# A change to a kernel

A Trainium2 kernel in raw Bass. Each change is traced through the code before it is run; then its result is given, and at the end why.

## The inputs

From the reference program:

~~~python
D_MODEL = 1024
BATCH = 1
SEQ = 256
DEPTH = 2
N_MIXERS = 2
N_A_LAYERS = (DEPTH + 1) // 2
N_B_LAYERS = DEPTH // 2
N_HEADS = 16
HEAD_DIM = 64
N_KV_HEADS = 4
GROUP = N_HEADS // N_KV_HEADS
IDX_HEADS = 8
IDX_DIM = 64
TOPK_MAX = 256
Q_BLOCK = 128
Q_W = N_HEADS * HEAD_DIM
KV_W = N_KV_HEADS * HEAD_DIM
IQ_W = IDX_HEADS * IDX_DIM
DSA_WIDTHS = (Q_W, KV_W, KV_W, IQ_W, IDX_DIM, IDX_HEADS)
DSA_IN = sum(DSA_WIDTHS)
DSA_SPLITS = tuple(int(s) for s in np.cumsum(DSA_WIDTHS)[:-1])
RWKV_HEAD = 64
RWKV_HEADS = D_MODEL // RWKV_HEAD
DECAY_LORA = 64
AAA_LORA = 64
GATE_LORA = 160
GN_EPS = 64e-5
D_FF = 2816
N_MOD = 9
RMS_EPS = 1e-6
kernel_name = "hybrid_dsa_rwkv7_macaron_adaln"
~~~

The reference program's inputs, by name, type and shape:

~~~text
x: float32 [1, 256, 1024]
c: float32 [1, 1024]
ada_w: float32 [2, 1024, 9216]
ada_b: float32 [2, 9216]
ffn_w_gu: float32 [2, 2, 1024, 5632]
ffn_w_down: float32 [2, 2, 2816, 1024]
dsa_w_in: float32 [1, 1024, 2120]
dsa_q_norm: float32 [1, 64]
dsa_k_norm: float32 [1, 64]
dsa_ik_norm: float32 [1, 64]
dsa_w_out: float32 [1, 1024, 1024]
rwkv_mu: float32 [1, 6, 1024]
rwkv_w_rkv: float32 [1, 3, 1024, 1024]
rwkv_w0: float32 [1, 1024]
rwkv_w1: float32 [1, 1024, 64]
rwkv_w2: float32 [1, 64, 1024]
rwkv_a0: float32 [1, 1024]
rwkv_a1: float32 [1, 1024, 64]
rwkv_a2: float32 [1, 64, 1024]
rwkv_g1: float32 [1, 1024, 160]
rwkv_g2: float32 [1, 160, 1024]
rwkv_k_k: float32 [1, 1024]
rwkv_k_a: float32 [1, 1024]
rwkv_r_k: float32 [1, 16, 64]
rwkv_ln_w: float32 [1, 1024]
rwkv_ln_b: float32 [1, 1024]
rwkv_w_out: float32 [1, 1024, 1024]
~~~

## The kernel

This version passes the check below. Parts that the changes do not touch are left out, as marked.

~~~python
from contextlib import ExitStack
import concourse.bass as bass
from concourse import mybir
P = 128
F32 = mybir.dt.float32
F32R = mybir.dt.float32r
BF16 = mybir.dt.bfloat16
ALU = mybir.AluOpType
ACT = mybir.ActivationFunctionType
AX = mybir.AxisListType
RMS_EPS = 1e-6
def trunk(nc, a, out):
    SEQ, D = a["x"].shape[1:]
    TT = SEQ // P
    KD = D // P
    FF = a["ffn_w_down"].shape[2]
    FB = 256
    NB = FF // FB
    HD = 64
    QH = a["dsa_w_out"].shape[1] // HD
    KVH = 4
# ... lines 22 to 33 left out
    HALF = 512
    NMOD = a["ada_w"].shape[2] // D
    HV = NMOD * D // HALF
    assert TT == 2 and KD == 8 and FF == NB * FB and NB == 11
    FFN_BLOCK0 = (0, 18, 29, 48)
    ADA_FRONT = 4
    FRONT = ((2, 0), (0, 2), (3, 1), (1, 3))
    FRONT_PIECES = (4, 2, 2, 4)
    ON_PE = 2
    ADA_FFN = ((4, 10), (17, 10), (27, 9), (36, 0))
    ADA_DSA = 14
    ctx = ExitStack()
    with ctx:
# ... lines 47 to 99 left out
        ada_raw = place("ada_raw", [P, 4, 2, HALF])
        ada_acc = place("ada_acc", [P, HALF])
        ada_bias = place("ada_bias", [P, HALF])
        spare_at = top["at"]
        front = place("front", [P, ADA_FRONT, KD, HALF], at=gu_hi_at)
        front_bias = place("front_bias", [P, ADA_FRONT, HALF], at=ada_at)
# ... lines 106 to 161 left out
        S = place("S", [P, KD, HD], at=r0 + 16384)
# ... lines 163 to 176 left out
        consts = sem("consts")
        c_in = sem("c_in")
# ... lines 179 to 183 left out
        ada_in = [sem(f"ada_in_{i}") for i in range(4)]
        bias_in = sem("bias_in")
        front_in = [[sem(f"front_in_{j}_{i}") for i in range(FRONT_PIECES[j])] for j in range(ADA_FRONT)]
        front_step = sem("front_step")
        ada_step = sem("ada_step")
        ada_sum = sem("ada_sum")
        mods_ready = sem("mods_ready")
# ... lines 191 to 196 left out
        d_done = [sem("d_done_0"), sem("d_done_1")]
# ... lines 198 to 305 left out
        ada_w = a["ada_w"].rearrange("l (k p) n -> l p k n", p=P)
# ... lines 307 to 310 left out
        GROUPS = [(0, "ik", None, 0), (1, "iq", 0, 0), (2, "iq", 1, 0), (3, "q", 0, 0), (6, "q", 0, 4), (7, "k", 0, 0),
# ... lines 312 to 319 left out
        def slice_of(f, b):
            v0 = ADA_FFN[f][0]
            if isinstance(b, int):
                return divmod(v0 + b, HV)
            layer = (v0 + 3) // HV
            return layer, b + (v0 - layer * HV)
        def run_blocks(eng, f, step):
            for first, count, loop in blocks_of(f):
                nv = ADA_FFN[f][1]
                if not loop:
                    for b in range(first, first + count):
                        step(b, b % 2, b < nv)
                else:
                    with eng.Fori(first, first + count - 1, 2) as b:
                        step(b, first % 2, first < nv)
                        step(b + 1, (first + 1) % 2, first < nv)
        def group_norm(eng, t, chained):
# ... lines 337 to 341 left out
            for d in range(2):
                ds = slice(d * HALF, (d + 1) * HALF)
                chained(eng.tensor_tensor(gn_sq[:], y_tok[:, t, ds], y_tok[:, t, ds], ALU.mult))
# ... lines 345 to 347 left out
        def group_scale(eng, t, chained):
# ... lines 349 to 353 left out
            vh = v_tok[:, t, :].rearrange("p (h c) -> p h c", c=HD)
            bonus = rstat[:, t * RH:(t + 1) * RH].unsqueeze(2).broadcast_to([P, RH, HD])
            chained(eng.tensor_tensor(vh, vh, bonus, ALU.mult))
            chained(eng.tensor_tensor(y, y, v_tok[:, t, :], ALU.add))
            for d in range(2):
                ds = slice(d * HALF, (d + 1) * HALF)
                eng.tensor_tensor(y_tok[:, t, ds], y_tok[:, t, ds], g_tok[:, t, ds], ALU.mult).then_inc(m_ready[t], 1)
        block = ctx.enter_context(nc.Block())
        @block.sync
        def _(sp):
            x = a["x"].rearrange("b (t p) d -> p (b t) d", p=P)
            sp.dma_start(ccol[:], a["c"].rearrange("b (k p) -> p (b k)", p=P)).then_inc(c_in, 16)
            sp.wait_ge(consts, 1)
            sp.dma_start(front_bias[0:1, :, :].rearrange("p v n -> p (v n)"), a["ada_b"][0:1, 0:ADA_FRONT * HALF]
                         ).then_inc(c_in, 16)
            def load_front(j):
                hv, slot = FRONT[j]
                n = KD // FRONT_PIECES[j]
                for i in range(FRONT_PIECES[j]):
                    sp.dma_start(front[:, slot, n * i:n * i + n, :],
                                 ada_w[0, :, n * i:n * i + n, hv * HALF:(hv + 1) * HALF]).then_inc(front_in[j][i], 16)
            load_front(0)
            sp.dma_start(h[:], x).then_inc(h_in, 16)
            load_front(1)
            load_front(2)
            def slot_free(n, i, first):
                if not first:
                    sp.wait_ge(split[i], n)
            def load_block(n, i, left, right, first=False):
                slot_free(n, i, first)
                dst = raw[:, i, :].rearrange("p (k g c) -> p k g c", k=4, g=2)
                sp.dma_start(dst[:, :, 0, :], left).then_inc(raw_in[i], 16)
                sp.dma_start(dst[:, :, 1, :], right).then_inc(raw_in[i], 16)
            def load_mixer_block(n, w, cols, buf=raw, free=False):
                width = cols.stop - cols.start
                for i in range(2):
                    slot_free(n, i, free)
                    dst = buf[:, i, 0:4 * width].rearrange("p (k c) -> p k c", k=4)
                    src = w.rearrange("(k p) c -> p k c", p=P)
                    for j in range(2):
                        sp.dma_start(dst[:, 2 * j:2 * j + 2, :], src[:, 4 * i + 2 * j:4 * i + 2 * j + 2, cols]
                                     ).then_inc(raw_in[i], 16)
            def dsa():
                for i, name in enumerate(("dsa_q_norm", "dsa_k_norm", "dsa_ik_norm")):
                    for e in range(2):
                        sp.dma_start(head_gain[e * HD:(e + 1) * HD, i:i + 1], a[name].rearrange("l c -> c l")
                                     ).then_inc(gains_in, 16)
                for i, (c0, width, _) in enumerate(DSA_IN):
                    load_mixer_block(DSA_BLOCK0 + i, a["dsa_w_in"][0], slice(c0, c0 + width))
                for i in range(2):
                    load_mixer_block(DSA_OUT0 + i, a["dsa_w_out"][0], slice(i * HALF, (i + 1) * HALF))
            def ffn(f):
                layer, j = divmod(f, 2)
                n0 = FFN_BLOCK0[f]
                def gate_up(b, n):
                    for i in range(2):
                        if f == 0 and isinstance(b, int) and b == 0 and i == 1:
                            load_front(3)
                        rows = ffn_gu[layer, j, :, 4 * i:4 * i + 4, :, bass.ds(b * FB, FB)]
                        load_block(n, i, rows[:, :, 0, :], rows[:, :, 1, :], isinstance(n, int) and n == 0)
                def step(b, odd, ada):
                    if isinstance(b, int) and b == 0:
                        gate_up(0, n0)
                    gate_up(b + 1, n0 + b + 1)
                    slot_free(f * (NB - 1) + b, 2, isinstance(b, int) and f * NB + b == 0)
                    sp.dma_start(raw[:, 2, :].rearrange("p (t d) -> p t d", t=2),
                                 ffn_dn[layer, j, :, bass.ds(b * 2, 2), :]).then_inc(raw_in[2], 16)
                run_blocks(sp, f, step)
                sp.wait_ge(ada_step, (sum(ADA_FFN[f]) - ADA_FRONT) * KD)
                if f:
                    sp.wait_ge(d_done[1], f * NB)
                sp.dma_start(last_raw[:], ffn_dn[layer, j, :, 2 * NB - 2:2 * NB, :]).then_inc(last_in, 16)
            def rwkv(q):
                for i in range(6):
                    sp.dma_start(mu[:, i, :], a["rwkv_mu"][0, i:i + 1, :].rearrange("o (k p) -> p (o k)", p=P)
                                 ).then_inc(rwkv_in, 16)
                for i, name in enumerate(("rwkv_w0", "rwkv_a0", "rwkv_k_k", "rwkv_k_a")):
                    sp.dma_start(cols[:, i, :], a[name].rearrange("o (k p) -> p (o k)", p=P)).then_inc(rwkv_in, 16)
                r_k = a["rwkv_r_k"].rearrange("o (k e) c -> (o e c) k", e=2)
                sp.dma_start(cols[:, 4, :], r_k).then_inc(rwkv_in, 16)
                load_mixer_block(V_BLOCK, a["rwkv_w_rkv"][0, 2], slice(0, HALF))
                sp.wait_ge(ada_step, (36 - ADA_FRONT) * KD)
                sp.wait_ge(d_done[1], 3 * NB)
                for name, dst in (("rwkv_w1", w1), ("rwkv_a1", a1), ("rwkv_g1", g1)):
                    sp.dma_start(dst[:], a[name][0].rearrange("(k p) n -> p k n", p=P)).then_inc(lora1_in, 16)
                sp.wait_ge(uT_ready, 4)
                sp.dma_start(wa2[0:WA, :], a["rwkv_w2"][0]).then_inc(lora2_in, 16)
                sp.dma_start(wa2[WA:2 * WA, :], a["rwkv_a2"][0]).then_inc(lora2_in, 16)
                sp.dma_start(g2[:, 0, :], a["rwkv_g2"][0, 0:P, :]).then_inc(lora2_in, 16)
                sp.dma_start(g2[0:GL - P, 1, :], a["rwkv_g2"][0, P:GL, :]).then_inc(lora2_in, 16)
                load_mixer_block(V_BLOCK + 1, a["rwkv_w_rkv"][0, 2], slice(HALF, D))
                for j in range(2):
                    for i in range(2):
                        load_mixer_block(R_BLOCK + 2 * j + i, a["rwkv_w_rkv"][0, j], slice(i * HALF, (i + 1) * HALF))
                blocks = [(t, c) for t in range(TT) for c in range(4)]
                def dram_block(i, t, c):
                    rows = slice((4 * t + c) * RH, (4 * t + c + 1) * RH)
                    return inv_dram[i][rows, :].rearrange("h (s u) -> s h u", s=CH)
                def sbuf_block(t, c):
                    return inv[c * CH:(c + 1) * CH, t, :, c * CH:(c + 1) * CH]
                sp.wait_ge(ba_out, 8)
                for t, c in blocks:
                    sp.dma_start(dram_block(0, t, c), sbuf_block(t, c)).then_inc(inv_saved, 16)
                sp.wait_ge(inv_saved, 16 * len(blocks))
                sp.wait_ge(tok_out, 12)
                sp.dma_start(inv_in[:].rearrange("p s u -> p (s u)"), inv_dram[0]).then_inc(inv_loaded, 16)
                sp.wait_ge(inv_made, 1)
                sp.dma_start(inv_dram[1], inv_out[:].rearrange("p s u -> p (s u)")).then_inc(inv_stored, 16)
                sp.wait_ge(inv_stored, 16)
# ... lines 463 to 472 left out
            ffn(0)
            dsa()
            ffn(1)
            ffn(2)
            rwkv(4)
            ffn(3)
            out_rows = out.rearrange("b (t p) d -> p (b t) d", p=P)
            for i in range(4):
                t, d = divmod(i, 2)
                sp.wait_ge(h_ready, 4 * 5 + i + 1)
                sp.dma_start(out_rows[:, t, d * HALF:(d + 1) * HALF], h[:, t, d * HALF:(d + 1) * HALF]
                             ).then_inc(stored, 16)
            sp.wait_ge(stored, 4 * 16)
        @block.gpsimd
        def _(pool):
            nc.gpsimd.memset(front_bias[:], 0.0).then_inc(consts, 1)
            nc.gpsimd.memset(stat[:, 8:9], RMS_EPS).then_inc(consts, 1)
            nc.gpsimd.memset(ident[:], 0.0).then_inc(consts, 1)
            nc.gpsimd.memset(ones[:], 1.0).then_inc(consts, 1)
            nc.gpsimd.memset(ada_bias[:], 0.0).then_inc(consts, 1)
            pool.wait_ge(consts, 5)
            nc.gpsimd.affine_select(out=ident[:], in_=ident[:], compare_op=ALU.not_equal, fill=1.0, base=0,
                                    pattern=[[-1, P]], channel_multiplier=1).then_inc(consts, 1)
            def causal(made, counts, buf, fill, masked):
                for t in range(TT):
                    pool.wait_ge(made, counts[t])
                    own = buf[:, t, t * P:(t + 1) * P]
                    nc.gpsimd.affine_select(out=own, in_=own, compare_op=ALU.is_ge, fill=fill, base=0,
                                            pattern=[[-1, P]], channel_multiplier=1).then_inc(masked, 1)
            nc.gpsimd.memset(masks[:], 1.0).then_inc(masks_made, 1)
            nc.gpsimd.memset(block_ones[:], 1.0).then_inc(masks_made, 1)
            made = {"masks": 2}
            def select(view, base, pattern, multiplier):
                pool.wait_ge(masks_made, made["masks"])
                nc.gpsimd.affine_select(out=view, in_=view, compare_op=ALU.is_ge, fill=0.0, base=base, pattern=pattern,
                                        channel_multiplier=multiplier).then_inc(masks_made, 1)
                made["masks"] += 1
            for i in range(2):
                view = masks[:, i, :].rearrange("p (c u) -> p c u", u=CH)
                select(view, 0, [[-CH, 4], [0, CH]], 1)
                select(view, CH - 1, [[CH, 4], [0, CH]], -1)
                select(view, i - 1, [[CH, 4], [1, CH]], -1)
# ... lines 515 to 522 stand in the diff
                ins = nc.gpsimd.tensor_scalar(gain[:, k, :], aT[:, k, :], cols[:, 3, k:k + 1], cols[:, 5, k:k + 1],
                                              ALU.mult, ALU.add)
            ins.then_inc(gain_ready, 1)
            pool.wait_ge(gain_ready, 1)
            for half in range(2):
                ks = slice(4 * half, 4 * half + 4)
                pool.wait_ge(rc_out, 6 + 2 * half)
                nc.gpsimd.tensor_tensor(kTc[:, ks, :], kTc[:, ks, :], gain[:, ks, :], ALU.mult).then_inc(kt_ready, 1)
                pool.wait_ge(kt_ready, half + 1)
                nc.gpsimd.tensor_tensor(gain[:, ks, :], rT[:, ks, :], kTc[:, ks, :], ALU.mult).then_inc(rk_ready, 1)
            pool.wait_ge(decay_out, 3)
            pool.wait_ge(g_ready[1], RWKV_OUT0)
            nc.gpsimd.tensor_tensor(kdT[:], kTc[:], cum[:], ALU.mult).then_inc(kd_ready, 1)
            for g in range(TT * RH // 4):
                t, h0 = divmod(4 * g, RH)
                pool.wait_ge(pairs_raw, 4 * g + 4)
                for i in range(3):
                    view = pairs[t][:, h0:h0 + 4, i, :]
                    mask = masks[:, i % 2 ^ 1, :].unsqueeze(1).broadcast_to([P, 4, P])
                    ins = nc.gpsimd.tensor_tensor(view, view, mask, ALU.mult)
                ins.then_inc(pairs_out, 1)
            steps = {"gn": 0}
            def chained(ins):
                steps["gn"] += 1
                ins.then_inc(gn_step, 1)
                pool.wait_ge(gn_step, steps["gn"])
            pool.wait_ge(rstd_ready, 1)
            pool.wait_ge(ln_in, 2 * 16)
            pool.wait_ge(bonus_out, 1)
            pool.wait_ge(g_out, 4)
            group_scale(nc.gpsimd, 0, chained)
        @block.tensor
        def _(pe):
            def ada_total(v, spread):
                pe.wait_ge(ada_step, (v - ADA_FRONT) * KD + KD)
                nc.tensor.matmul(spread[:], ones[:], ada_acc[:], start=True, stop=True).then_inc(ada_sum, 1)
            def front_products(j):
                spread = TB[j % 2]
                if j >= 2:
                    pe.wait_ge(mods_ready, j - 1)
# ... lines 563 to 621 left out
            def turn_hidden(ub, half, first=False):
                pe.wait_ge(hid_ready[half], ub + 1)
                if not first:
# ... lines 625 to 628 left out
            def down_last(f, half):
                pe.wait_ge(hT_ready[half], f * NB + NB)
                if half == 0:
                    pe.wait_ge(last_ready, f + 1)
                for d in range(2):
# ... lines 634 to 637 left out
                    mm.then_inc((d_first if d == 0 else d_done)[half], 1)
            def down(f, ub, half, start):
# ... lines 640 to 647 left out
                mm.then_inc(d_done[half], 1)
            def ffn(f, q):
# ... lines 650 to 657 left out
                v0, nv = ADA_FFN[f]
                def step(b, odd, ada):
                    ub, par = f * NB + b, (n0 + odd) % 2
                    peeled = isinstance(b, int)
                    if not (peeled and b == 0):
                        pe.wait_ge(hid_ready[0], ub)
                    if not (peeled and n0 + b == 0):
                        gate_up(n0 + b, par, 0)
                    if not (peeled and b == 0):
                        turn_hidden(ub - 1, 1, peeled and ub == 1)
                        if nv and not (peeled and b > nv):
                            pe.wait_ge(hT_ready[0], ub)
                            ada_total(v0 + b - 1, TB[0])
                        down(f, ub - 1, 0, peeled and b == 1)
                        pe.wait_ge(hid_ready[1], ub)
                    elif f:
                        turn_tile(q, 1)
                        pe.wait_ge(xT_ready, turned + 4)
                    if not (peeled and n0 + b == 0):
                        gate_up(n0 + b, par, 1)
                    if nv and not (peeled and (b == 0 or b > nv)):
                        pe.wait_ge(mods_ready, v0 + b)
                    turn_hidden(ub, 0, peeled and ub == 0)
                    if not (peeled and b == 0):
                        down(f, ub - 1, 1, peeled and b == 1)
                run_blocks(pe, f, step)
                last = f * NB + NB - 1
                n, par = n0 + NB - 1, (n0 + NB - 1) % 2
# ... lines 686 to 688 left out
                if nv == NB - 1:
                    pe.wait_ge(hT_ready[0], last)
                    ada_total(v0 + nv - 1, TB[0])
                down(f, last - 1, 0, False)
                if nv == NB - 1:
                    pe.wait_ge(mods_ready, v0 + nv)
# ... lines 695 to 703 left out
            def dsa(q):
                for i, (_, width, _) in enumerate(DSA_IN):
# ... lines 706 to 714 left out
                    if i in (1, 2, 3):
                        ada_total(ADA_DSA - 1 + i, TB[i % 2])
                def turn_group(g):
                    b, what, t, first = GROUPS[g]
# ... lines 719 to 724 left out
                    else:
# ... lines 726 to 730 left out
                        tiles = [z[:, t, c0 + (first + j) * P:c0 + (first + j + 1) * P] for j in range(4)]
                    if b >= 6:
                        pe.wait_ge(mods_ready, ADA_DSA + 3)
# ... lines 734 to 773 left out
            def attend(hh):
# ... lines 775 to 778 left out
                v0 = V0 + hh // (QH // KVH) * HD
                out_rows = bank[6 + j % 2][e * HD:(e + 1) * HD, :]
                nc.tensor.matmul(out_rows[:, 0:SEQ], z[:, 0, v0:v0 + HD], probsT[:, hh % 2, 0:SEQ],
                                 start=True, stop=False, skip_group_check=True)
                nc.tensor.matmul(out_rows[:, P:SEQ], z[:, 1, v0:v0 + HD], probsT[:, hh % 2, SEQ:SEQ + P],
                                 start=False, stop=True, skip_group_check=True).then_inc(o_ready, 1)
            def rwkv(q):
# ... lines 786 to 808 left out
                for t in range(TT):
                    ts = slice(t * P, (t + 1) * P)
                    for d in range(2):
                        ds = slice(d * HALF, (d + 1) * HALF)
                        nc.tensor.matmul(acc[t][d][:], hid_g[:, 0, ts], g2[:, 0, ds], start=True, stop=False)
                        mm = nc.tensor.matmul(acc[t][d][:], hid_g[0:GL - P, 1, ts], g2[0:GL - P, 1, ds],
# ... lines 815 to 947 left out
                        mm.then_inc(u_mm, 1)
                    if c == 4:
                        pe.wait_ge(ys_out, 2)
                    for e in range(2):
                        hr = slice(e * HD, (e + 1) * HD)
                        for j in range(KD):
                            mm = nc.tensor.matmul(bank[4 + e][rows, j * HD:(j + 1) * HD],
                                                  AR[hr, j, t, 1, cc * CH:(cc + 1) * CH], S[hr, j, :],
                                                  start=True, stop=True, tile_position=(e * HD, cc * CH))
                    mm.then_inc(ys_ready, 1)
                    pe.wait_ge(u_ready, 2 * c + 2)
                    if c < NC - 1:
                        state_update(c, 1, U, bank[2]).then_inc(s_mm, 1)
                    if c < NC - 2:
                        pe.wait_ge(kv_out, c + 1)
                        state_update(c + 1, 2, v_tok, bank[3]).then_inc(kv_mm, 1)
                    if c in (4, 5):
                        outputs(0, range(8 * (c - 4), 8 * (c - 3)))
                pe.wait_ge(y_sum, 2)
                outputs(1, range(RH))
                for i in range(4):
                    t, d = divmod(i, 2)
                    pe.wait_ge(m_ready[t], d + 1)
                    for k in range(4):
                        mm = nc.tensor.transpose(bank[i][:, k * P:(k + 1) * P],
                                                 y_tok[:, t, (4 * d + k) * P:(4 * d + k + 1) * P], ident[:])
                    mm.then_inc(m_turned, 1)
                pe.wait_ge(m_split, 4)
                mixer_out(q, RWKV_OUT0)
            pe.wait_ge(consts, 6)
            pe.wait_ge(c_ready, 2)
            for j in range(3):
                front_products(j)
                front_total(j)
            ffn(0, 0)
            dsa(1)
            ffn(1, 2)
            ffn(2, 3)
            rwkv(4)
# ... lines 987 to 1003 stand in the diff
            def round_block(n, par, first=False, width=HALF, buf=raw, free=False, halves=range(2)):
                if not (first or free):
                    act.wait_ge(g_ready[1], n - 1)
                for i in halves:
                    act.wait_ge(raw_in[i], 32 * n + 32)
                    nc.scalar.copy(gu_hi[:, par, 4 * i:4 * i + 4, 0:width],
                                   buf[:, i, 0:4 * width].rearrange("p (k c) -> p k c", k=4)).then_inc(hi_ready[i], 1)
            def round_last(f):
                act.wait_ge(last_in, 16 * f + 16)
                nc.scalar.copy(last_hi[:], last_raw[:]).then_inc(last_hi_ready, 1)
            def round_down(f, ub, first):
                if not first:
                    act.wait_ge(d_done[1], ub)
                act.wait_ge(raw_in[2], 16 * (ub - f) + 16)
                nc.scalar.copy(dn_hi[:], raw[:, 2, :].rearrange("p (t d) -> p t d", t=2)
                               ).then_inc(hi_ready[2], 1)
            def silu(n, ub, half, first=False):
                act.wait_ge(g_ready[half], n + 1)
                if not first:
                    act.wait_ge(t_ready[half], ub)
                nc.scalar.activation(hid[:, half, :], G[half][:, 0:FB], ACT.Silu).then_inc(silu_done[half], 1)
            def round_hidden(ub, half, first=False):
                act.wait_ge(t_ready[half], ub + 1)
                if not first:
                    act.wait_ge(d_done[half], ub)
                nc.scalar.copy(hT_hi[:, half], TB[half][:, 0:2 * P].rearrange("p (t c) -> p t c", t=2)
                               ).then_inc(hT_hi_ready[half], 1)
            def turned_x(i):
                act.wait_ge(xn_turned, i + 1)
                d, t = divmod(i, 2)
                nc.scalar.copy(xT_hi[:, 4 * d:4 * d + 4, t * P:(t + 1) * P],
                               bank[4 + i][:].rearrange("p (k c) -> p k c", k=4)).then_inc(xT_hi_ready, 1)
            def squares_of_h(q):
                act.wait_ge(h_in, 16)
                for t in range(TT):
                    if q:
                        act.wait_ge(h_ready, 4 * q if t else 4 * q - (1 if q in (2, 5) else 2))
                    if t:
                        act.wait_ge(half_square, t)
                    nc.scalar.activation(junk[:], h[:, t, :], ACT.Square,
                                         accum_out=stat[:, t:t + 1]).then_inc(half_square, 1)
            def root_table():
                nc.scalar.activation(stat[:, 9:10], stat[:, 8:9], ACT.Sqrt)
            def deviation(q, t):
                for d in range(2):
                    act.wait_ge(h_ready, 4 * (q - 1) + 2 * t + d + 1)
                    act.wait_ge(half_square, 4 * q - 2 + 2 * t + d)
                    nc.scalar.activation(junk[:, d * HALF:(d + 1) * HALF], h[:, t, d * HALF:(d + 1) * HALF], ACT.Square,
                                         accum_out=stat[:, 10 + 2 * t + d:11 + 2 * t + d]).then_inc(half_square, 1)
                act.wait_ge(tile_var, 2 * q + t)
                nc.scalar.activation(stat[:, 4 + t:5 + t], stat[:, 2 + t:3 + t], ACT.Sqrt, bias=stat[:, 8:9], scale=1.0 / D
                                     ).then_inc(tile_root, 1)
            def turned_tile(q, t, plain=False):
                for d in range(2):
                    act.wait_ge(xn_turned, 4 * q + 2 * t + d + 1)
                    src = bank[2 * t + d][:].rearrange("p (k c) -> p k c", k=4)
                    part = (slice(None), slice(4 * d, 4 * d + 4), slice(t * P, (t + 1) * P))
                    if plain:
                        nc.scalar.copy(uT[part], src).then_inc(uT_ready, 1)
                    else:
                        nc.scalar.copy(xT_hi[part], src).then_inc(xT_hi_ready, 1)
            def dsa(q):
                def round_in(i):
                    n = DSA_BLOCK0 + i
# ... lines 1068 to 1075 stand in the diff
                        act.wait_ge(g_ready[half], DSA_BLOCK0 + i + 1)
                        nc.scalar.copy(dst(half), G[half][:, 0:width]).then_inc(z_out[half], 1)
                    if i < len(DSA_IN) - 1:
# ... lines 1079 to 1086 stand in the diff
                            r = dstat[:, roots[0]:roots[1]]
                            act.wait_ge(mean_ready, i)
                            nc.scalar.activation(r, r, ACT.Sqrt).then_inc(mean_root, 1)
                act.wait_ge(gains_in, 6 * 16)
                for g, (b, what, t, first) in enumerate(GROUPS):
                    act.wait_ge(group_turned, g + 1)
                    gain = {"q": 0, "k": 1, "ik": 2, "iq": None}[what]
                    src = bank[b][:].rearrange("p (j c) -> p j c", j=4)
                    if what == "ik":
                        dst, src = ikT[:], bank[b][:, 0:SEQ]
                    elif what == "q":
                        dst = qT[:, first:first + 4, t * P:(t + 1) * P]
                    else:
                        dst = (kT if what == "k" else iqT)[:, :, t * P:(t + 1) * P]
                    if gain is None:
                        nc.scalar.copy(dst, src).then_inc(group_out, 1)
                    else:
                        nc.scalar.activation(dst, src, ACT.Copy, scale=head_gain[:, gain:gain + 1]).then_inc(group_out, 1)
                for i, (b, _, _) in enumerate(SCORES):
                    act.wait_ge(scores_ready, i + 1)
                    act.wait_ge(k_normed, TT)
                    if i >= 2:
                        act.wait_ge(relu_used, i - 1)
                    nc.scalar.activation(relu[:, i % 2, :], bank[b][:], ACT.Relu).then_inc(relu_ready, 1)
                for i in range(2 * QH + 1):
                    if i < 2 * QH:
                        t = i % 2
                        act.wait_ge(max_ready, i + 1)
                        nc.scalar.activation(probs[:, i % 4, 0:(t + 1) * P], probs[:, i % 4, 0:(t + 1) * P], ACT.Exp,
                                             bias=dstat[:, 8 + i % 4:9 + i % 4],
                                             accum_out=dstat[:, 12 + i % 4:13 + i % 4]).then_inc(exp_ready, 1)
                    if i >= 4 and i % 2 == 0:
                        turned_probs(i // 2 - 2)
                for hh in range(QH - 1, QH):
                    turned_probs(hh)
                act.wait_ge(oT_out, QH // 2)
                for i in range(2):
                    ks = slice(4 * i, 4 * i + 4)
                    nc.scalar.copy(xT_hi[:, ks, :], oT[i]).then_inc(oT_hi_ready, 1)
# ... lines 1126 to 1220 left out
                    for d in range(2):
                        act.wait_ge(x1_ready, 2 * t + d + 1)
                        nc.scalar.copy(U[:, t, d * HALF:(d + 1) * HALF], bank[b0 + d][:]).then_inc(x1_out, 1)
                for t, (b0, b1) in enumerate(((6, 2), (4, 0))):
                    for d in range(2):
                        act.wait_ge(u0_ready, 2 * t + d + 1)
                        nc.scalar.copy(U0[:, t, d * HALF:(d + 1) * HALF], bank[b0 + d][:]).then_inc(u0_out, 1)
                    for d in range(2):
                        act.wait_ge(wt_ready, 2 * t + d + 1)
                        nc.scalar.copy(WT[:, 4 * d:4 * d + 4, t * P:(t + 1) * P],
                                       bank[b1 + d][:].rearrange("p (k c) -> p k c", k=4)).then_inc(wt_out, 1)
                for t in range(TT):
                    updates_out([(1, 2, 3), (4, 5, 6)][t])
                    act.wait_ge(ys_ready, 4 * t + 4)
                    for e in range(2):
                        nc.scalar.copy(y_tok[:, t, :].rearrange("p (j e c) -> p j e c", e=2, c=HD)[:, :, e, :],
                                       bank[4 + e][:].rearrange("p (j c) -> p j c", c=HD)).then_inc(ys_out, 1)
                round_block(RWKV_OUT0, 0, buf=out_raw, free=True)
                act.wait_ge(gn_var, 1)
                nc.scalar.activation(rstat[:, 64:64 + RH], rstat[:, 32:32 + RH], ACT.Sqrt).then_inc(gn_root, 1)
                act.wait_ge(yg_ready, 4)
                act.wait_ge(gn_var, 2)
                nc.scalar.activation(rstat[:, 64 + RH:64 + 2 * RH], rstat[:, 32 + RH:32 + 2 * RH], ACT.Sqrt
                                     ).then_inc(gn_root, 1)
                round_block(RWKV_OUT0 + 1, 1, free=True)
                for i in range(4):
                    act.wait_ge(m_turned, i + 1)
                    t, d = divmod(i, 2)
                    nc.scalar.copy(xT_hi[:, 4 * d:4 * d + 4, t * P:(t + 1) * P],
                                   bank[i][:].rearrange("p (k c) -> p k c", k=4)).then_inc(m_hi, 1)
                root_table()
                deviation(q + 1, 0)
                turned_tile(q + 1, 0)
            def ffn(f, q):
                n0 = FFN_BLOCK0[f]
                v0, nv = ADA_FFN[f]
                if f in (1, 3):
                    act.wait_ge(g_ready[0], n0)
                    round_block(n0, n0 % 2, free=True)
# ... lines 1260 to 1267 stand in the diff
                    if not (peeled and b == 0):
# ... lines 1269 to 1276 stand in the diff
                        round_hidden(ub - 1, 1, peeled and ub == 1)
                        if nv and not (peeled and b > nv):
                            copy_mods(v0 + b - 1, slice_of(f, b - 1)[1], TB[0])
                run_blocks(act, f, step)
                last, n = f * NB + NB - 1, n0 + NB - 1
                follows = f in (0, 1, 2)
                width = DSA_SMALL if f == 0 else HALF
                silu(n - 1, last - 1, 1)
                round_hidden(last - 1, 0)
                round_down(f, last - 1, False)
                round_last(f)
                if follows:
                    round_block(n + 1, (n + 1) % 2, width=width, halves=range(0, 1))
                silu(n, last, 0)
                round_hidden(last - 1, 1)
                if nv == NB - 1:
                    copy_mods(v0 + nv - 1, slice_of(f, nv - 1)[1], TB[0])
                if follows:
                    round_block(n + 1, (n + 1) % 2, width=width, halves=range(1, 2))
                round_hidden(last, 0)
                if follows:
                    root_table()
                    deviation(q + 1, 0)
                silu(n, last, 1)
                if follows:
                    turned_tile(q + 1, 0, plain=f == 2)
                round_hidden(last, 1)
                if follows:
                    root_table()
            act.wait_ge(c_in, 2 * 16)
            nc.scalar.activation(cact[:], ccol[:], ACT.Silu).then_inc(c_ready, 1)
            nc.scalar.activation(c_wide[:], ccol[:, 0:ON_PE].unsqueeze(2).broadcast_to([P, ON_PE, P]), ACT.Silu
                                 ).then_inc(c_ready, 1)
            act.wait_ge(consts, 6)
            copy_mods(0, FRONT[0][0], TB[0])
            squares_of_h(0)
            act.wait_ge(tile_var, 1)
            nc.scalar.activation(stat[:, 4:6], stat[:, 2:4], ACT.Sqrt).then_inc(tile_root, 1)
            copy_mods(1, FRONT[1][0], TB[1])
# ... lines 1316 to 1323 left out
            ffn(0, 0)
            dsa(1)
            ffn(1, 2)
            ffn(2, 3)
            rwkv(4)
            ffn(3, 5)
        @block.vector
        def _(dve):
            count = {"step": 0, "root": 0}
            def chain(ins):
                count["step"] += 1
                ins.then_inc(dve_step, 1)
                dve.wait_ge(dve_step, count["step"])
            def ada_products(v):
                u = v - ADA_FRONT
                dve.wait_ge(bias_in, 16 * u + 16)
                dve.wait_ge(ada_sum, v)
                for k in range(KD):
                    if k % 2 == 0:
                        dve.wait_ge(ada_in[k // 2], 16 * u + 16)
                    if k:
                        dve.wait_ge(ada_step, u * KD + k)
                    nc.vector.scalar_tensor_tensor(out=ada_acc[:], in0=ada_raw[:, k // 2, k % 2, :],
                                                   scalar=cact[:, k:k + 1], in1=ada_acc[:] if k else ada_bias[:],
                                                   op0=ALU.mult, op1=ALU.add).then_inc(ada_step, 1)
            def front_products(j):
                if j >= 2:
                    dve.wait_ge(ada_sum, j - 1)
                hv, slot = FRONT[j]
                total = front_acc[j % 2]
                for k in range(ON_PE, KD):
# ... lines 1355 to 1358 left out
                    nc.vector.scalar_tensor_tensor(out=total, in0=front[:, slot, k, :], scalar=cact[:, k:k + 1],
                                                   in1=total if k > ON_PE else front_bias[:, hv, :],
# ... lines 1361 to 1375 left out
            def first_modulate():
# ... lines 1377 to 1385 left out
                dve.wait_ge(mods_ready, 2)
# ... lines 1387 to 1392 left out
                dve.wait_ge(mods_ready, 4)
# ... lines 1394 to 1420 left out
            def scaled(q, t, scale):
                for d in range(2):
# ... lines 1423 to 1427 left out
                    count["step"] += 1
# ... lines 1429 to 1443 left out
            def residual(q, t, gate, last):
                for d in range(2):
                    if d:
                        dve.wait_ge(d_done[t], last + 1)
                    else:
                        dve.wait_ge(d_first[t], last // NB + 1)
# ... lines 1450 to 1463 left out
            def rwkv(q):
# ... lines 1465 to 1565 left out
                def outputs_in(t):
                    for d in range(2):
                        ds = slice(d * HALF, (d + 1) * HALF)
                        dve.wait_ge(yg_ready, 2 * t + d + 1)
                        dve.wait_ge(ys_out, 2 * t + 2)
                        nc.vector.tensor_tensor(y_tok[:, t, ds], y_tok[:, t, ds], bank[6 + d][:], ALU.add
# ... lines 1572 to 1628 left out
            def ffn(f, q):
# ... lines 1630 to 1637 left out
                v0, nv = ADA_FFN[f]
                def step(b, odd, ada):
                    ub, n = f * NB + b, n0 + b
                    peeled = isinstance(b, int)
                    if not (peeled and b == 0):
                        times_up(ub - 1, 1)
                        rest_of_hidden(ub - 1, 0)
                        rest_of_down(f, ub - 1)
                    rest_of_block(n + 1, (n0 + odd + 1) % 2)
                    times_up(ub, 0)
                    if not (peeled and b == 0):
                        rest_of_hidden(ub - 1, 1)
                    if ada:
                        ada_products(v0 + b)
                run_blocks(dve, f, step)
                last, n = f * NB + NB - 1, n0 + NB - 1
# ... lines 1654 to 1666 left out
                dve.wait_ge(mods_ready, (14, 27, 36, 36)[f])
# ... lines 1668 to 1693 left out
            def dsa(q):
# ... lines 1695 to 1704 left out
                for i in range(3):
                    rest_in(i + 1)
                    ada_products(ADA_DSA + i)
# ... lines 1708 to 1797 left out
            ffn(0, 0)
            dsa(1)
            ffn(1, 2)
            ffn(2, 3)
            rwkv(4)
            ffn(3, 5)
_INS = ['x', 'c', 'ada_w', 'ada_b', 'ffn_w_gu', 'ffn_w_down', 'dsa_w_in', 'dsa_q_norm', 'dsa_k_norm', 'dsa_ik_norm',
# ... lines 1805 to 1822 left out
~~~

## The check

Each version is built for the chip and then run in the instruction-level simulator with its race detector on. The run must end, and the outputs must be finite and agree with the reference within bounds. A version can fail by a data race, a semaphore race, a deadlock, NaN or inf, wrong values, a read of memory that it has not written, or a refusal by the build. The simulator fills memory that was never written with NaN and refuses most reads of bytes that still belong to an earlier tile. The race detector takes semaphore waits and drains, with what follows from them, as order. Queue order serves between TensorE's matmuls and transposes, except in the row-tile case below; on another engine it does not order a compute instruction's write after an earlier compute instruction's read, whatever the distance. It also counts as data races, when nothing orders them, two engines on one PSUM bank and 32-partition quadrant, reads included; two matmuls from different row tiles of one tiling mode into one bank and quadrant; and two Pool instructions in which different Q7 cores both read or both write the same 16 partitions, the cores being counted from each operand's start partition. A wait on an engine's compute instruction covers its earlier compute instructions. Most reads of SBUF or PSUM bytes last written under another tensor's name are refused, padding included.

## Change 1, to the kernel above

~~~diff
--- before.py
+++ after.py
@@ -515,8 +515,33 @@
             view = block_ones[:].rearrange("p (e c) -> p e c", e=2)
             select(view, 0, [[-HD, 2], [0, HD]], 1)
             select(view, HD - 1, [[HD, 2], [0, HD]], -1)
+            def load_ada(v, layer, hv, first=False):
+                done = (v - ADA_FRONT) * KD
+                if not first:
+                    pool.wait_ge(ada_step, done - KD + 1)
+                pool.dma_start(ada_bias[0:1, :], a["ada_b"][layer:layer + 1, bass.ds(hv * HALF, HALF)]
+                              ).then_inc(bias_in, 16)
+                for i in range(4):
+                    if not first:
+                        pool.wait_ge(ada_step, done + 2 * i - 6)
+                    pool.dma_start(ada_raw[:, i], ada_w[layer, :, 2 * i:2 * i + 2, bass.ds(hv * HALF, HALF)]
+                                  ).then_inc(ada_in[i], 16)
+            def ffn(f):
+                v0 = ADA_FFN[f][0]
+                if f == 2:
+                    pool.wait_ge(d_done[1], f * NB)
+                def step(b, odd, ada):
+                    if ada:
+                        load_ada(v0 + b, *slice_of(f, b), isinstance(b, int) and v0 + b == ADA_FRONT)
+                run_blocks(pool, f, step)
+            ffn(0)
+            pool.wait_ge(d_done[1], NB)
+            for i in range(3):
+                load_ada(ADA_DSA + i, 0, ADA_DSA + i)
             causal(relu_used, (2, 6), score, NEG, score_masked)
             causal(offset_ready, (1, 2), offset, HIDDEN, offset_masked)
+            ffn(1)
+            ffn(2)
             pool.wait_ge(reads_ready, 1)
             pool.wait_ge(wa_out, 2 * KD)
             for k in range(KD):
@@ -987,17 +1012,6 @@
             ffn(3, 5)
         @block.scalar
         def _(act):
-            def load_ada(v, layer, hv, first=False):
-                done = (v - ADA_FRONT) * KD
-                if not first:
-                    act.wait_ge(ada_step, done - KD + 1)
-                act.dma_start(ada_bias[0:1, :], a["ada_b"][layer:layer + 1, bass.ds(hv * HALF, HALF)]
-                              ).then_inc(bias_in, 16)
-                for i in range(4):
-                    if not first:
-                        act.wait_ge(ada_step, done + 2 * i - 6)
-                    act.dma_start(ada_raw[:, i], ada_w[layer, :, 2 * i:2 * i + 2, bass.ds(hv * HALF, HALF)]
-                                  ).then_inc(ada_in[i], 16)
             def copy_mods(v, hv, spread):
                 act.wait_ge(ada_sum, v + 1)
                 nc.scalar.copy(mods[:, bass.ds(hv, 1), :].rearrange("p a n -> p (a n)"), spread[:]).then_inc(mods_ready, 1)
@@ -1068,8 +1082,6 @@
                     round_block(n, n % 2, width=DSA_IN[i][1] if i < len(DSA_IN) else HALF)
                 deviation(q, 1)
                 turned_tile(q, 1)
-                act.wait_ge(d_done[1], NB)
-                load_ada(ADA_DSA, 0, ADA_DSA)
                 round_in(1)
                 for i, (_, width, dst) in enumerate(DSA_IN):
                     for half in range(TT):
@@ -1079,8 +1091,6 @@
                         round_in(i + 2)
                     if i in (1, 2, 3):
                         copy_mods(ADA_DSA - 1 + i, ADA_DSA - 1 + i, TB[i % 2])
-                    if i in (0, 1):
-                        load_ada(ADA_DSA + 1 + i, 0, ADA_DSA + 1 + i)
                     if i:
                         roots = {1: (0, 2), 2: (16, 16 + 2 * QH), 3: (4, 4 + 2 * KVH)}.get(i)
                         if roots:
@@ -1260,8 +1270,6 @@
                 if f:
                     deviation(q, 1)
                     turned_tile(q, 1)
-                if f == 2:
-                    act.wait_ge(d_done[1], f * NB)
                 def step(b, odd, ada):
                     ub, n = f * NB + b, n0 + b
                     peeled = isinstance(b, int)
@@ -1269,8 +1277,6 @@
                         silu(n - 1, ub - 1, 1, peeled and ub == 1)
                         round_hidden(ub - 1, 0, peeled and ub == 1)
                         round_down(f, ub - 1, peeled and ub == 1)
-                    if ada:
-                        load_ada(v0 + b, *slice_of(f, b), peeled and v0 + b == ADA_FRONT)
                     round_block(n + 1, (n0 + odd + 1) % 2, peeled and n == 0)
                     silu(n, ub, 0, peeled and ub == 0)
                     if not (peeled and b == 0):
~~~

### Trace

1. The hunks in diff order.
- Hunk 1, Pool: adds `load_ada`, `ffn(f)`, `ffn(0)`, a wait on `d_done[1]`, three loads for slices 14 to 16, then `ffn(1)` and `ffn(2)` after the two `causal` calls. It touches `ada_bias[0:1]`, `ada_raw[:, 0..3]`, `bias_in`, `ada_in[0..3]`, `ada_step` and `d_done[1]`.
- Hunk 2, Activation: removes the `load_ada` definition.
- Hunks 3 and 4, Activation `dsa`: remove `act.wait_ge(d_done[1], NB)` and the loads for 14, 15 and 16.
- Hunk 5, Activation `ffn`: removes the `f == 2` wait on `d_done[1]`.
- Hunk 6, Activation `step`: removes the per-block load.
- No PSUM bank, shape or space changes.

2. Operand legality on the new engine. `pool.dma_start(ada_raw[:, i], ...)` moves float32 from DRAM to SBUF. The Trainium skill's DMA page lists DMAs issued from GpSimd as a normal path (SWDGE), with completion increments of 16, all engines posting. There is no transpose and no PSUM operand. Source and destination share a dtype. Legal.

3. Semaphore counts. For v = 4, u = 0: DVE waits `bias_in` >= 16 and `ada_in[k // 2]` >= 16, and each gets one +16. For v = 5: done = 8, so the bias load waits `ada_step` >= 1 (k = 0 of slice 4 has read `ada_bias`), and piece i waits `ada_step` >= 8 + 2i - 6 = 2, 4, 6, 8, so both k of that piece are consumed. For v = 16: done = 96, bias waits 89, pieces wait 90 to 96. Each piece is loaded again only after DVE has waited on its previous count, so two DMAs in flight do not share a semaphore ambiguously. Closed by `pool.wait_ge(ada_step, done + 2 * i - 6)`.

4. Order of slices. `ADA_FFN` gives f = 0 slices 4 to 13, then 14 to 16, f = 1 slices 17 to 26, f = 2 slices 27 to 35. Pool calls them in that order, 32 in total, matching `(36 - ADA_FRONT)`. f = 3 has nv = 0 and needs no call.

5. Can Pool deadlock? `pool.wait_ge(d_done[1], NB)` needs ffn 0 to finish, and ffn 0 needs only slices 4 to 13, already issued. Slices 14 to 16 wait for `ada_step` 73 to 96, produced by ffn 0 and by `ada_products(ADA_DSA + i)` in the DVE `dsa`, where each wait needs only the previous slice. `causal` then waits on `relu_used`, later in the same mixer. ffn 1 loads follow `offset_ready`, with no mask left behind them that the DSA part needs. `pool.wait_ge(d_done[1], 22)` at f = 2 needs slices up to 26 only. No cycle appears in the printed lines.

6. The `last_raw` load on SP waits `ada_step` >= (14 - 4) * 8 = 80 for f = 0, which suggests that `last_raw` shares bytes with the ada staging. Does a slice 14 load overtake it? Pool still waits `d_done[1]` >= 11 before slice 14, and >= 22 before slice 27. The removed Activation waits are carried over for these two places.

7. What else sat before the first load on Activation? Before, slice 4's load had `first` true and no wait of its own, but the queue ahead of it held `act.wait_ge(c_in, 2 * 16)`, `act.wait_ge(consts, 6)`, `copy_mods(0, ...)` with `ada_sum` >= 1, `tile_var`, and `copy_mods(1, ...)` with `ada_sum` >= 2. Lines 1316 to 1323 are left out and may hold more.

8. What sits before it on Pool? Only memsets, `pool.wait_ge(consts, 5)`, the `affine_select` calls, and waits on `masks_made`. Every one is met by Pool's own instructions. Nothing on the Pool queue waits for `c_in`, `ada_sum`, `mods_ready` or any DVE semaphore before `ffn(0)`. In `ffn(0)` trip b = 0, v0 + b = 4 = `ADA_FRONT`, so `first` is true and all five DMAs go out without a wait.

9. Which bytes do they write? `ada_bias[0:1]` was zeroed by Pool's fifth constant memset, and `consts` >= 5 orders that. `ada_raw` is [P, 4, 2, 512] float32, 16384 bytes per partition, 4096 per piece. `front_bias` is [P, 4, 512] float32, 8192 bytes, placed `at=ada_at`. The line that sets `ada_at` is left out. It sits beside `gu_hi_at`, used for `front` as an overlay, and `front_bias` is likewise an overlay with an explicit address, so it reads as the base of the ada staging; then pieces 0 and 1 of `ada_raw` cover `front_bias` exactly.

10. Who uses `front_bias`? Pool zeroes it (ordered by `consts` >= 5). SP writes row 0 with `sp.dma_start(front_bias[0:1, :, :]..., a["ada_b"]...)`, which signals `c_in`. DVE reads `front_bias[:, hv, :]` as `in1` at k = `ON_PE` for each j = 0 to 3, with hv = 2, 0, 3, 1. For j = 2 DVE first waits `ada_sum` >= 1, and for j = 3 `ada_sum` >= 2, so those reads come well after the front weights arrive.

11. Is the SP write ordered before Pool's piece 0 or 1? SP waits `consts` >= 1 and issues its DMA; its completion raises `c_in`. Pool never waits on `c_in`. The Trainium skill's DMA page says nothing orders two DMAs except the completion semaphore, even on one queue, and here the issuers differ. So partition 0 of the shared bytes has two DMA writes with nothing between them.

12. Are the DVE reads ordered before it? The j = 0 read has no path to Pool: no Pool wait descends from a DVE instruction before slice 4. The later reads are worse: Pool needs only a few memsets and selects, while DVE waits for front weights of 16 KiB per partition each. The staging DMA would therefore tend to land before j = 2 and j = 3 read the bias. Those reads would also find bytes under the name `ada_raw`, which the check refuses separately. The unordered write against SP's DMA or the j = 0 read comes earlier.

13. Is anything else moved early? For slices 17 on, Pool loads after the `causal` calls rather than after Activation's DSA work. Whether a DSA buffer overlaps the staging is in left-out placement lines, so this stays undecided. `Fori` on Pool runs the same `blocks_of` list with `bass.ds` addresses, and nothing printed makes it fail.

14. Weighing. Counts, slice order and the `last_raw` guards close. The first slice does not: its implicit guard was Activation's queue position behind the front copies, and the move to Pool dropped it. If `ada_at` is the staging base, the `ada_raw` pieces 0 and 1 race with the `front_bias` DMA and with the DVE bias reads. The missing order holds on every schedule. The refused stale read ranks second, as it needs a later read. A data race is the forecast.

Verdict before the run: it fails with a data race (chance of passing: 5 in 100).

### Result

The version failed with a data race.

~~~text
RaceCondition: Single-core race (core 0)
WRITE(ada_raw_76) without proper synchronization with prior op WRITE(front_bias_80) that updates c_in to 32, but this WRITE only waited on c_in >= 0. Both are SDMA packets (numbered per (queue, engine) ring, over the whole run, in the order their producers registered them): prior is packets on HWDGE queue of SP (qSPDynamicHW) engines 0 (#1 on engine 0); current is packets on SWDGE queue 0 (qPoolDynamic) engines 0,1,2,3,4,5,6,7,8,9,10,11,12,13,14,15 (#1 on engine 0): different DMA queues, and nothing but a waited semaphore orders packets across queues. Remedy: wait the earlier DMA's semaphore b [cut]
Prior Instruction I-150 :  SP DMACopy wait:S[consts]>=1 out=[dt.float32@front_bias_80_set:[[2048, 1], [1, 2048]]] in=[dt.float32@in_ada_b_dram_set:[[2048, 1], [1, 2048]]] queue=qSPDynamicHW mode=Copy oob_is_err=True cce_op=AluOpType.bypass single_packet=False ant_dge_precooked=True  update:S[c_in]+=16
Current Instruction I-839 :  PL DMACopy out=[dt.float32@ada_raw_76_set:[[4096, 128], [512, 2], [1, 512]]] in=[dt.float32@in_ada_w_dram_set+2048:[[9216, 128], [1179648, 2], [1, 512]]] queue=qPoolDynamic mode=Copy oob_is_err=True cce_op=AluOpType.bypass single_packet=False ant_dge_precooked=False  update:S[ada_in_0]+=16
~~~

## Trying a fix

Steps 8 to 11 found it: I-839, slice 4's unguarded load of `ada_raw`, overwrites `front_bias`, which I-150 writes, raising `c_in` to 32. Pool must wait for the order that Activation's queue position gave, at slices 4, 14, 17 and 27. The message's remedy is cut.

~~~diff
--- before.py
+++ after.py
@@ -529,4 +529,6 @@
             def ffn(f):
                 v0 = ADA_FFN[f][0]
+                pool.wait_ge(mods_ready, v0)
+                pool.wait_ge(xn_turned, 4 * (0, 2, 3)[f] + 4)
                 if f == 2:
                     pool.wait_ge(d_done[1], f * NB)
@@ -537,4 +539,5 @@
             ffn(0)
             pool.wait_ge(d_done[1], NB)
+            pool.wait_ge(xn_turned, 8)
             for i in range(3):
                 load_ada(ADA_DSA + i, 0, ADA_DSA + i)
~~~

`mods_ready` at 4 follows `ada_sum` at 4, hence the front products, the bias reads and, through `c_ready`, `c_in` at 32. `xn_turned` at 4, 8, 12 and 16 matches what Activation had waited for before slices 4, 14, 17 and 27, so neither a cycle nor an early overlay write is expected. The risks are a left-out Activation read not covered by the turns, and loops on Pool, which had none. Chance of passing: 85 in 100.

The patched version passed the check.

The pass confirms that the patched order is enough in the simulator; the patched version was not run on a chip. The patch cures the fault but adds more order than it shows to be needed: the guards for slices 14, 17 and 27 were not tested alone and guess at left-out placement, as slice 4's chain guesses at lines 1316 to 1323. Loops on Pool were not new: change 1 had added `run_blocks(pool, f, step)`.

## Why change 1 failed

The deciding rule, that between two DMAs on different queues only a waited semaphore gives order, is in the message and in the Trainium skill's DMA page. Before the change, `act.wait_ge(c_in, 2 * 16)` and the `copy_mods` calls protected the first load by their place on Activation's queue. A chip could be harmed too: nothing fixes the order in which the two transfers land, and DVE could add weights as bias.

The trace in hindsight. The forecast was right. Steps 8 and 11 decided it. Step 11 is too broad in the words "even on one queue": within one ring a later packet's write does come after an earlier packet's read. That order covers no write after an earlier write and nothing across queues, so it does not help this pair. Step 9 guessed, from left-out placement, that `front_bias` lies on the `ada_raw` bytes; the message confirms the overlap for the reported pair, though not the full extent claimed.

The recounts hold: 32 slices, waits 89 and 90 to 96 for slice 16, 8192 and 16384 bytes.

Step 12's second fault, DVE reading `front_bias` after staging has landed, was not reached. The patched version likely lacks it, because of `pool.wait_ge(mods_ready, v0)`, which is 4 for the first slice. Steps 6 and 13 rested on left-out placement. The patched version passed with added waits at those places, so its run does not tell whether they were needed.

To carry over. When a DMA moves to another engine's queue, list the waits that stood before it on the old queue, above all for a first trip that skips its own waits, and check each buffer placed over the destination against what the new queue has waited for.
